# A change to a kernel

A Trainium2 kernel in raw Bass. Each change is traced through the code before it is run; then its result is given, and at the end why.

## The inputs

From the reference program:

~~~python
D_MODEL = 2048
BATCH = 1
SEQ = 256
DEPTH = 1
CTX_LEN = 256
GRID_W = 64
N_BRANCH = 4
BRANCH_W = D_MODEL // N_BRANCH
GROUP_W = 128
N_GROUPS = BRANCH_W // GROUP_W
N_IN_SLICES = 8
IN_W = N_IN_SLICES * BRANCH_W
POOL_WINDOWS = (2, 4, 8, 16)
CHUNK = 128
CONV_W = 4
LRU_C = 8.0
NA_HEADS = N_GROUPS
NA_HEAD_DIM = GROUP_W
NA_WIN_R = 8
NA_WIN_C = 16
D_FF = -(-(8 * D_MODEL) // (3 * 256)) * 256
EPS = 1e-6
NEG_INF = -1e30
kernel_name = "hybrid_pool_sgu_rglru_natten_gated_merge"
_drawn_inputs = setup_inputs
def setup_inputs(seed: int = 0) -> dict:
    key = jax.random.key(seed)
    ks = jax.random.split(key, 32)
    f32 = jnp.float32
    D = D_MODEL
    def nrm(k, shape, std):
        return jax.random.normal(k, shape, f32) * std
    a_c = jax.random.uniform(ks[21], (DEPTH, 2, BRANCH_W), f32, 0.9, 0.999)
    a_base = a_c ** (1.0 / LRU_C)
    return {
        "x": nrm(ks[0], (BATCH, SEQ, D), 1.0),
        "c": nrm(ks[1], (BATCH, D), 1.0),
        "ctx": nrm(ks[2], (BATCH, CTX_LEN, D), 1.0),
        "c_ctx": nrm(ks[3], (D,), 1.0),
        "w_mod": nrm(ks[4], (DEPTH, D, 6 * D), 0.5 * D ** -0.5),
        "b_mod": nrm(ks[5], (DEPTH, 6 * D), 0.02),
        "g_mix": 1.0 + nrm(ks[6], (DEPTH, D), 0.02),
        "g_ffn": 1.0 + nrm(ks[7], (DEPTH, D), 0.02),
        "g_final": 1.0 + nrm(ks[8], (D,), 0.02),
        "w_in": nrm(ks[9], (DEPTH, D, IN_W), D ** -0.5),
        "w_pool": nrm(ks[10], (DEPTH, N_GROUPS, GROUP_W, GROUP_W), GROUP_W ** -0.5),
        "pool_scale": 1.0 + nrm(ks[11], (DEPTH, BRANCH_W), 0.1),
        "gmlp_ln_g": 1.0 + nrm(ks[12], (DEPTH, BRANCH_W), 0.02),
        "w_sp": nrm(ks[13], (DEPTH, N_GROUPS, CHUNK, CHUNK), CHUNK ** -0.5),
        "b_sp": 1.0 + nrm(ks[14], (DEPTH, N_GROUPS, CHUNK), 0.1),
        "conv_w": nrm(ks[15], (DEPTH, CONV_W, BRANCH_W), CONV_W ** -0.5),
        "conv_b": nrm(ks[16], (DEPTH, BRANCH_W), 0.02),
        "w_rg": nrm(ks[17], (DEPTH, 2, N_GROUPS, GROUP_W, GROUP_W), GROUP_W ** -0.5),
        "b_rg": nrm(ks[18], (DEPTH, 2, BRANCH_W), 0.1),
        "w_ig": nrm(ks[19], (DEPTH, 2, N_GROUPS, GROUP_W, GROUP_W), GROUP_W ** -0.5),
        "b_ig": nrm(ks[20], (DEPTH, 2, BRANCH_W), 0.1),
        "lru_lam": jnp.log(a_base) - jnp.log1p(-a_base),
        "rpb": nrm(ks[22], (DEPTH, NA_HEADS, 2 * NA_WIN_R - 1, 2 * NA_WIN_C - 1), 0.1),
        "w_branch": nrm(ks[23], (DEPTH, N_BRANCH, BRANCH_W, D), BRANCH_W ** -0.5),
        "w_gate": nrm(ks[24], (DEPTH, D, N_BRANCH, D), D ** -0.5),
        "w_out": nrm(ks[25], (DEPTH, D, D), D ** -0.5),
        "w_ffn_gate": nrm(ks[26], (DEPTH, D, D_FF), D ** -0.5),
        "w_ffn_up": nrm(ks[27], (DEPTH, D, D_FF), D ** -0.5),
        "w_ffn_down": nrm(ks[28], (DEPTH, D_FF, D), D_FF ** -0.5),
    }
def setup_inputs(seed=0):
    import zlib
    import numpy as np
    out = dict(_drawn_inputs(seed))
    spreads = {}
    factors = {'g_mix': 5.79,
     'g_ffn': 33.597,
     'g_final': 23.021,
     'pool_scale': 14.576,
     'gmlp_ln_g': 67.16,
     'b_sp': 14.015,
     'b_rg': 23.971,
     'b_ig': 20.673,
     'rpb': 200.0,
     'conv_b': 10.387}
    for name, (base, spread) in spreads.items():
        noise = np.random.default_rng([zlib.crc32(name.encode()), seed]).standard_normal(out[name].shape)
        drawn = base * np.exp(spread * noise) if base else spread * noise
        out[name] = __import__('jax').numpy.asarray(drawn.astype(out[name].dtype))
    for name, factor in factors.items():
        out[name] = (out[name] * factor).astype(out[name].dtype)
    return out
~~~

## The kernel

This version passes the check below. Parts that the changes do not touch are left out, as marked.

~~~python
from contextlib import ExitStack
import numpy as np
import concourse.bass as bass
from concourse import mybir
F32 = mybir.dt.float32
F32R = mybir.dt.float32r
ALU = mybir.AluOpType
ACT = mybir.ActivationFunctionType
AX_X = mybir.AxisListType.X
P = 128
D = 2048
T = 256
KT = D // P
BW = 512
# ... lines 15 to 18 left out
RING = 4
PC = 2 * BW
# ... lines 21 to 45 left out
BLK = NB * 8 + NB * 2
OUT0 = MIX0 + 4 * BLK
FFN0 = OUT0 + 4 * 8
# ... lines 49 to 54 left out
PA_BMOD, PA_GMIX, PA_GFFN = 0, 96, 112
PB_PS, PB_CW, PB_CB, PB_BR, PB_BI, PB_LAM = 0, 4, 20, 24, 32, 40
# ... lines 57 to 65 left out
class Own:
    def __init__(self, eng, sem):
        self.eng, self.sem, self.n, self.i, self.per = eng, sem, 0, None, 0
    def did(self, ins):
        ins.then_inc(self.sem, 1)
        self.n += 1
        return ins
    def wait(self, back=0):
        n = self.n - back
        self.eng.wait_ge(self.sem, n if self.i is None else n + self.i * self.per)
# ... lines 76 to 82 left out
def build(nc, x, c, ctx, c_ctx, w_mod, b_mod, g_mix, g_ffn, g_final, w_in, w_pool, pool_scale,
# ... lines 84 to 86 left out
    with ctxs:
# ... lines 88 to 92 left out
        HI = sb("HI", [P, RING, PC], F32R)
        LO = sb("LO", [P, RING, PC], F32R)
        H = sb("H", [P, 2, KT, 2, T], F32R)
        HX = H[:, 1, :, :, :]
# ... lines 97 to 100 left out
        CST = sb("CST", [P, CST_N])
        IDENT = CST[:, 0:P]
        PA = sb("PA", [P, P])
        PB = sb("PB", [P, PB_N])
        MC1 = sb("MC1", [P, 2 * KT, 2])
        A1 = sb("A1", [P, KT, 2])
        MC2 = sb("MC2", [P, 4 * KT])
        A2 = sb("A2", [P, KT])
        EPSC = sb("EPSC", [P, 1])
        ST = sb("ST", [P, 64])
        LRC = sb("LRC", [P, 8, 8])
        MR = sb("MR", [P, 2, BW])
        ACCM = sb("ACCM", [P, 2, BW])
        ATT = sb("ATT", [P, 8704])
# ... lines 115 to 124 left out
        MG = ATT[:, 4096:8192].rearrange("p (f e) -> p f e", f=4)
# ... lines 126 to 130 left out
        BR = sb("BR", [P, 12896])
        XTOK = BR[:, 0:8192].rearrange("p (s n) -> p s n", s=4)
        MROW = BR[:, 8192:9216]
        RAWX = BR[:, 9216:12288].rearrange("p (s e) -> p s e", s=3)
        CROW = BR[0:2 * KT, 8192:8320]
        SCP = BR[:, 12288:12800].rearrange("p (k n) -> p k n", k=KT)
        PICK = BR[:, 12800:12802]
        LP = BR[:, 0:2080].rearrange("p (g s w) -> p g s w", g=G4, s=2)
        LG = BR[:, 2080:3104]
        RC = BR[:, 2080:3104].rearrange("p (g t) -> p g t", g=G4)
        U = BR[:, 3104:4128].rearrange("p (g t) -> p g t", g=G4)
        V = BR[:, 4128:5152].rearrange("p (s n) -> p s n", s=2)
        ZP = BR[:, 5152:6240].rearrange("p (g w) -> p g w", g=G4)
        Z = BR[:, 6240:7264].rearrange("p (b e) -> p b e", b=2)
        YF = BR[:, 7264:8288].rearrange("p (g t) -> p g t", g=G4)
        PR = BR[:, 6240:8288].rearrange("p (u e) -> p u e", u=4)
        SW = BR[:, 8288:11360].rearrange("p (m n) -> p m n", m=24)
        WSPT = BR[:, 11360:11872].rearrange("p (g n) -> p g n", g=G4)
        LNG = BR[:, 11872:12384]
# ... lines 150 to 156 stand in the diff
        ACCB = BR[:, 10368:11904].rearrange("p (s e) -> p s e", s=3)
        JUNK = ATT[:, 8192:8704]
        TMP = ATT[:, 7168:8192].rearrange("p (s n) -> p s n", s=2)
        DG = ATT[:, 7168:7424].rearrange("p (s n) -> p s n", s=2)
        GROW = (MR[:, 0, :], MR[:, 1, :], ACCM[:, 0, :], ACCM[:, 1, :])
        GROWS = (MR.rearrange("p s e -> p (s e)"), ACCM.rearrange("p s e -> p (s e)"))
        GFB = BR[:, 10368:12416]
# ... lines 164 to 169 stand in the diff
            slot = p % MOD_RING
            extra = (MR.rearrange("p s e -> p (s e)"), ACCM.rearrange("p s e -> p (s e)"), RAW[:, 2, :], RAW[:, 3, :])
            return RAWX[:, slot, :] if slot < 3 else extra[slot - 3]
        def flat(ap):
            return ap.rearrange("p (b e) -> p b e", b=2)
        toeplitz = nc.dram_tensor("toeplitz_rows", [NB * NDR * GRID * PITCH], F32, kind="Internal").ap()
        landed = [sem(f"piece_landed{s}") for s in range(RING)]
        mod1_landed = [sem(f"mod1_landed{s}") for s in range(MOD_RING)]
        keys_landed = [sem(f"keys_landed{s}") for s in range(2)]
        hi_done = sem("hi_done")
        lo_done = sem("lo_done")
        used = sem("piece_used")
        own_a, own_v = sem("act_own"), sem("dve_own")
        S = {}
        def s(name):
            if name not in S:
                S[name] = sem(name)
            return S[name]
# ... lines 188 to 195 left out
        def _(sp):
# ... lines 197 to 206 left out
            def piece(p, j, view, q, col):
                sp.wait_ge(lo_done, p + 1)
                sp.dma_start(RAW[:, j % RING, :].rearrange("p (t n) -> p t n", t=2),
                             view[:, q, :, bass.ds(col, BW)]).then_inc(landed[j % RING], 16)
            sp.dma_start(CROW[0:KT, :], c[0].rearrange("(a n) -> a n", n=P)).then_inc(s("crow_in"), 16)
            sp.dma_start(CROW[KT:2 * KT, :], c_ctx.rearrange("(a n) -> a n", n=P)).then_inc(s("crow_in"), 16)
            sp.dma_start(CST[:, :], cst).then_inc(s("cst_in"), 16)
            tokens = (ctx[0, 0:P, :], ctx[0, P:T, :], x[0, 0:P, :], x[0, P:T, :])
            for k in range(4):
                sp.dma_start(XTOK[:, k, :], tokens[k]).then_inc(s(f"tokens{k}"), 16)
# ... lines 217 to 249 left out
            with sp.Fori(1, FC - 1) as m:
# ... lines 251 to 253 left out
                for j in range(8):
                    sp.wait_ge(lo_done, base + 8 + j + 1)
                    sp.dma_start(RAW[:, j % RING, :].rearrange("p (t n) -> p t n", t=2),
                                 v_fd[:, bass.ds(m * 2 - 2 + j % 2, 1), :, j // 2 * BW:j // 2 * BW + BW])\
                        .then_inc(landed[j % RING], 16)
# ... lines 259 to 277 left out
        def _(pool):
# ... lines 279 to 287 left out
]
            for dst, r0, src in rows:
                n = src.shape[0]
                pool.dma_start(dst[r0:r0 + n, :], src).then_inc(s("rows_in"), 16)
# ... lines 292 to 296 left out
            pool.dma_start(toeplitz.rearrange("(r c m) -> r c m", r=NB * NDR, c=GRID),
                           RP.unsqueeze(1).to_broadcast([NB * NDR, GRID, PITCH])).then_inc(s("toeplitz_out"), 16)
            pool.wait_ge(s("h_free"), 1)
            pool.wait_ge(s("toeplitz_out"), 16)
            for half in range(2):
                for h in range(NB):
                    src = bass.AP(toeplitz.tensor, (h * NDR + 1 - half) * GRID * PITCH + GRID - 1,
                                  [[PITCH - 1, GRID], [GRID * PITCH, 6], [1, GRID]])
                    pool.dma_start(TB[half * GRID:(half + 1) * GRID, h, :, :], src).then_inc(s("tb_in"), 16)
# ... lines 306 to 309 left out
            pool.dma_start(LNG, gmlp_ln_g.to_broadcast([P, BW])).then_inc(s("small_in"), 16)
            pool.dma_start(BSP, b_sp.rearrange("a g n -> a (g n)").to_broadcast([P, BW])).then_inc(s("small_in"), 16)
            pool.dma_start(RC.rearrange("p g t -> p (g t)"), rc.rearrange("(a n) -> a n", a=1).to_broadcast([P, 4 * T]))\
                .then_inc(s("small_in"), 16)
            def mod_group(g, slots, ring, landed):
                for k in range(KT):
                    pool.wait_ge(s("mod_used"), g * KT + (k + 3 - ring))
                    pool.dma_start(slots[:, k % ring, :], w_mod[0, k * P:(k + 1) * P, bass.ds(2 * D + g * BW, BW)])\
                        .then_inc(s(f"{landed}{k % ring}"), 16)
            with pool.Fori(0, EARLY) as g:
                mod_group(g, MR, 2, "mod_landed")
            pool.wait_ge(s("branches_made"), 1)
            with pool.Fori(EARLY, 9) as g:
                mod_group(g, MR4, 4, "mod4_landed")
            for t in range(2):
                pool.dma_start(XM[:, t, :], x[0, t * P:(t + 1) * P, :]).then_inc(s("x_again"), 16)
            with pool.Fori(9, 16) as g:
# ... lines 327 to 333 stand in the diff
        @block.scalar
        def _(act):
            own = Own(act, own_a)
            def key_high(p):
                act.wait_ge(keys_landed[p % 2], 16 * (p // 2 + 1))
                act.wait_ge(used, p + 1)
                act.activation(HI[:, p % RING, :], RAW[:, p % 2, :], ACT.Copy).then_inc(hi_done, 1)
            def high(base4, j):
                act.wait_ge(landed[j % RING], base4 * 16 + 16 * (j // 4 + 1 - 16 // RING))
                act.wait_ge(used, base4 * 4 + j + 1)
                act.activation(HI[:, j % RING, :], RAW[:, j % RING, :], ACT.Copy).then_inc(hi_done, 1)
            act.wait_ge(s("consts_set"), 1)
            act.wait_ge(s("c_turned"), 1)
            act.activation(ST[:, 16:48], ps[:, 6, 0:2 * KT], ACT.Sigmoid).then_inc(s("sigc"), 1)
            def input_context(q):
# ... lines 349 to 352 left out
                for k in (2 * q, 2 * q + 1):
                    i = act.activation(XT[:, 0, k, :], XT[:, 0, k, :], ACT.Identity, scale=A1[:, k, 1:2], bias=MC1[:, k, 1:2])
                i.then_inc(s("hc_float"), 1)
            def input_high(q):
                act.wait_ge(s("hc_float"), q + 1)
                act.wait_ge(s("h_float"), q + 1)
                act.activation(H[:, :, 2 * q:2 * q + 2, 0, :], XT[:, :, 2 * q:2 * q + 2, :], ACT.Copy).then_inc(s("h_hi"), 1)
            for k in range(4):
                act.wait_ge(s(f"tokens{k}"), 16)
                act.activation(ATT[:, k * D:(k + 1) * D], XTOK[:, k, :], ACT.Square, accum_out=ST[:, k:k + 1])\
                    .then_inc(s("ssq"), 1)
            act.wait_ge(s("ssq"), 4)
            act.activation(ST[:, 4:8], ST[:, 0:4], ACT.Sqrt, bias=EPSC[:, 0:1], scale=1.0 / D).then_inc(s("rms"), 1)
            for b in range(0, 16, 2):
                act.wait_ge(s("x_turned"), b + 1)
                act.activation(XT[:, b // 8, b % 4 * 4:b % 4 * 4 + 4, b // 4 % 2 * P:b // 4 % 2 * P + P],
                               ps[:, b % 4, :].rearrange("p (k t) -> p k t", k=4), ACT.Copy).then_inc(s("xt_act"), 1)
            for q in range(4):
# ... lines 371 to 373 left out
                for part in range(2):
# ... lines 375 to 377 left out
                    act.activation(MROW[:, part * BW:(part + 1) * BW], ps[:, 6, :], ACT.Copy).then_inc(s("mrow"), 1)
# ... lines 379 to 386 left out
            def evac_win(n):
                sl = WIN_ORDER[n]
                if sl != S_LRU:
                    act.wait_ge(used, 14 + 4 if n == 0 else 8 * n + 8 + 4)
# ... lines 391 to 399 left out
                elif sl == S_LRU:
                    for g in range(G4):
                        if g < 3:
                            act.wait_ge(s("lru_slice"), g + 1)
                        else:
                            act.wait_ge(used, 8 * n + 8 + 4)
# ... lines 406 to 420 left out
            def gate(f, n, b):
                act.wait_ge(used, f * BLK + (MIX0 + 8 * n + 8 + 4))
# ... lines 423 to 428 left out
                act.activation(flat(S4[:, n, :]), pair(b), ACT.Sigmoid).then_inc(s("gate_read"), 1)
            def straight(w):
# ... lines 431 to 436 left out
                if w == 18:
# ... lines 438 to 440 left out
                    act.activation(LRC[:, 1, :], LRC[:, 0, :], ACT.Exp, scale=-1.0).then_inc(s("explam"), 1)
# ... lines 442 to 445 left out
                if w == 55:
                    act.wait_ge(s("v_stats"), 1)
                    act.activation(ST[:, 32:34], ST[:, 28:32].rearrange("p (t e) -> p t e", e=2)[:, :, 1], ACT.Sqrt,
                                   bias=EPSC[:, 0:1]).then_inc(s("v_std"), 1)
                for half, w0 in enumerate((ATT_A, ATT_B)):
                    if w == w0 + 4:
                        for u in range(4):
                            act.wait_ge(s("row_max"), 4 * half + u + 1)
                            act.activation(PR[:, u, :], ps[:, 4 + u, :], ACT.Exp, bias=ST[:, 8 + u:9 + u],
                                           accum_out=ST[:, 12 + u:13 + u]).then_inc(s("exps"), 1)
                    if w == w0 + 11:
                        for u in range(4):
                            act.wait_ge(s("p_turned"), 4 * half + u + 1)
                            if half:
                                act.wait_ge(s("att_av"), 2)
                            act.activation(PT[:, u // 2, :, u % 2 * P:u % 2 * P + P],
                                           ps[:, 4 + u, :].rearrange("p (j t) -> p j t", j=4), ACT.Copy).then_inc(s("pt"), 1)
                    if w == w0 + 16:
                        for hh in range(2):
                            act.wait_ge(s("att_av"), 2 * half + hh + 1)
                            act.wait_ge(used, 8 * 3 + 8 + 4)
                            act.activation(Y[:, 12 + 2 * half + hh, 0, :], ps[:, 4 + 2 * hh, 0:T], ACT.Copy).then_inc(s("att_hi"), 1)
                if w == SMALL_MM + 4:
                    act.wait_ge(s("pool_mm"), 1)
                    for g in range(G4):
                        act.activation(Y[:, g, 0, :], ps[:, 4 + g // 2, g % 2 * T:g % 2 * T + T], ACT.Copy,
                                       scale=PB[:, PB_PS + g:PB_PS + g + 1]).then_inc(s("pool_hi"), 1)
                if w == SMALL_MM + 5:
                    act.wait_ge(s("sgu_float"), 1)
                    act.activation(Y[:, 4:8, 0, :], YF, ACT.Copy).then_inc(s("sgu_hi"), 1)
                if w == 70:
                    act.wait_ge(s("gelu_arg"), 1)
                    act.activation(S4[:, 3, :], S4[:, 3, :], ACT.Sigmoid, scale=2.0 * (2.0 / np.pi) ** 0.5).then_inc(s("gelu_sig"), 1)
                for g in range(G4):
                    if w == LRU_AT[g] + 4:
                        for d in range(2):
# ... lines 482 to 488 left out
                            act.activation(LT[:, d, 0, :], ps[:, 4 + 2 * d, :], ACT.Sigmoid, bias=PB[:, PB_BR + col:PB_BR + col + 1]).then_inc(s("lru_r"), 1)
                            act.activation(LT[:, d, 1, :], ps[:, 5 + 2 * d, :], ACT.Sigmoid, bias=PB[:, PB_BI + col:PB_BI + col + 1]).then_inc(s("lru_i"), 1)
                    if w == LRU_AT[g] + 5:
                        for d in range(2):
# ... lines 493 to 495 left out
                            act.activation(LT[:, d, 2, :], LT[:, d, 0, :], ACT.Tanh, scale=LRC[:, 6, col:col + 1]).then_inc(s("lru_t"), 1)
                            act.activation(LT[:, d, 3, :], LT[:, d, 0, :], ACT.Exp, scale=LRC[:, 7, col:col + 1]).then_inc(s("lru_e"), 1)
                    if w == LRU_AT[g] + 8:
                        for d in range(2):
                            act.wait_ge(s("lru_w"), 2 * g + d + 1)
                            act.activation(LT[:, d, 2, :], LT[:, d, 2, :], ACT.Sqrt).then_inc(s("lru_s"), 1)
                    if w == LRU_AT[g] + 11:
                        act.wait_ge(s("lru_float"), g + 1)
                        act.activation(Y[:, 8 + g, 0, :], HS, ACT.Copy).then_inc(s("lru_hi"), 1)
                if w in (75, 83, 91, 99):
                    gate(0, (w - 75) // 8, 2 * ((w - 75) // 8 % 2))
            for w in range(16, 104):
                high((WIN0 + w) // 4, w % 4)
                straight(w)
            with act.Fori(1, 4) as f:
                for w in range(BLK):
                    high(f * (BLK // 4) + (MIX0 + w) // 4, w % 4)
# ... lines 513 to 515 left out
                    if w == MG_TURN_AT + 5:
                        act.wait_ge(s("mg_turned"), f)
                        act.activation(MG[:, bass.ds(f - 1, 1), :].rearrange("p o (b e) -> p (o b) e", b=2), pair(6), ACT.Copy)\
                            .then_inc(s("mg_set"), 1)
            def merged(f):
                src = pair(6).rearrange("p b e -> p (b e)") if f == 3 else MG[:, f, :]
                return src.rearrange("p (k t) -> p k t", k=4)
            def merged_high(f):
# ... lines 524 to 527 left out
                act.wait_ge(used, MIX0 + 3 * BLK + 32 + 4)
                act.activation(HX[:, 4 * f:4 * f + 4, 0, :], merged(f), ACT.Copy).then_inc(s("mg_hi"), 1)
            def gate1_rows(half):
                act.wait_ge(s("gate1_spread"), 1)
                act.activation(GROWS[half], pair(4 + 2 * half).rearrange("p b e -> p (b e)"), ACT.Copy).then_inc(s("gate1_rows"), 1)
            def square(n):
                act.wait_ge(s("xm_new"), n + 1)
                for t in range(2):
                    if n or t:
# ... lines 537 to 546 stand in the diff
                for j in range(8):
                    w = 8 * n + j
                    high((OUT0 + 8 * n) // 4, j)
                    if w == 5:
                        merged_high(3)
                    if w in (9, 10):
# ... lines 553 to 581 stand in the diff
                act.wait_ge(s("hid_turned"), m + 1)
                act.activation(hid[:, :, 0, :], pair(2).rearrange("p b (k t) -> p (b k) t", k=2), ACT.Copy).then_inc(s("hid_hi"), 1)
            for w in range(10, 16):
                high(FFN0 // 4, w)
                if w == 11:
                    ffn_gate(0, FFN0 + 7)
            with act.Fori(1, FC - 1) as m:
                base = LOOP0 - 24 + m * 24
                for w in range(24):
                    high((LOOP0 - 24) // 4 + m * 6, w)
# ... lines 592 to 595 left out
            for w in range(32):
                high(PRE0 // 4, w)
# ... lines 598 to 603 left out
            for i in range(8):
                n, t = i // 2, i % 2
                if i == 6:
                    act.activation(ST[:, 63:64], EPSC[:, 0:1], ACT.Sqrt)
# ... lines 608 to 610 left out
                act.activation(JUNK, XM[:, t, n * BW:(n + 1) * BW], ACT.Square,
                               accum_out=ST[:, t * 4 + n:t * 4 + n + 1]).then_inc(s("sqf"), 1)
                if n == 3:
# ... lines 614 to 618 left out
                    act.activation(OTOK[:, 0, t, :], OTOK[:, 0, t, :], ACT.Copy, scale=ST[:, 10 + t:11 + t]).then_inc(s("rows_act"), 1)
        @block.vector
        def _(dve):
            own = Own(dve, own_v)
            tt, ts, stt = dve.tensor_tensor, dve.tensor_scalar, dve.scalar_tensor_tensor
            def key_low(p):
                dve.wait_ge(hi_done, p + 1)
                tt(LO[:, p % RING, :], RAW[:, p % 2, :], HI[:, p % RING, :], ALU.subtract).then_inc(lo_done, 1)
            def low(p, j):
                dve.wait_ge(hi_done, p + 1)
                tt(LO[:, j % RING, :], RAW[:, j % RING, :], HI[:, j % RING, :], ALU.subtract).then_inc(lo_done, 1)
            dve.memset(EPSC[:, :], EPS).then_inc(lo_done, 1)
# ... lines 631 to 638 left out
            own.did(dve.reduce_sum(PICK, IDENT.rearrange("p (g j) -> p j g", g=4)[:, 0:2, :], AX_X)); own.wait()
# ... lines 640 to 646 left out
            def mod1_columns(q, part):
                dve.wait_ge(s("mod1_turned"), 2 * q + part + 1)
                rows = ps[:, 7, 64 + 16 * q + 8 * part:72 + 16 * q + 8 * part].rearrange("p (k w) -> p k w", w=2)
                k0 = (1 - part) * KT + 4 * q
                bias = PA[:, PA_BMOD + k0:PA_BMOD + k0 + 4]
                tt(MC1[:, k0:k0 + 4, :], rows, bias.unsqueeze(2).to_broadcast([P, 4, 2]), ALU.add).then_inc(s("mod1_read"), 1)
# ... lines 653 to 669 left out
            own.did(dve.reciprocal(ST[:, 4:8], ST[:, 4:8])); own.wait()
            for k in range(4):
                ts(XTOK[:, k, :], XTOK[:, k, :], ST[:, 4 + k:5 + k], None, ALU.mult).then_inc(s("rows_scaled"), 1)
# ... lines 673 to 701 left out
            def split_low(hi_sem, n, lo, src, hi_ap, done):
                dve.wait_ge(s(hi_sem), n)
                tt(lo, src, hi_ap, ALU.subtract).then_inc(s(done), 1)
# ... lines 705 to 723 left out
            def straight(w):
# ... lines 725 to 824 left out
                for g in range(G4):
# ... lines 826 to 835 left out
                    if w in (LRU_AT[g] + 9, LRU_AT[g] + 10):
                        for d in (w - LRU_AT[g] - 9,):
# ... lines 838 to 843 left out
                            else:
# ... lines 845 to 847 left out
                                dve.tensor_tensor_scan(R[:, T:2 * T][:, ::-1], EA[:, T:2 * T][:, ::-1], I[:, T:2 * T][:, ::-1],
                                                       R[:, 0:1], ALU.mult, ALU.add).then_inc(s("lru_scan"), 1)
                    if w == LRU_AT[g] + 10:
# ... lines 851 to 853 left out
                        own.did(tt(HS, LT[:, 0, 0, T:2 * T], LT[:, 1, 0, T:2 * T], ALU.add)); own.wait()
                        tt(HS, HS, LG[:, g * T:g * T + T], ALU.mult).then_inc(s("lru_float"), 1)
# ... lines 856 to 873 left out
            def merge(f, n, b):
                dve.wait_ge(used, f * BLK + (MIX0 + 34 + 2 * n + 4))
                dve.wait_ge(s("gate_read"), f * 4 + (n + 1))
                m = flat(MG[:, 3, :])
                if n == 0:
                    if not isinstance(f, int):
                        dve.wait_ge(s("mg_turned"), f)
                    tt(m, pair(b), flat(S4[:, n, :]), ALU.mult).then_inc(s("merge_read"), 1)
                    dve.wait_ge(s("merge_read"), f * 4 + (n + 1))
                    dve.memset(ST[:, 54:55], 0.0).then_inc(s("merge_add"), 1)
                else:
                    tt(flat(S4[:, n, :]), pair(b), flat(S4[:, n, :]), ALU.mult).then_inc(s("merge_read"), 1)
                    dve.wait_ge(s("merge_read"), f * 4 + (n + 1))
                    dve.wait_ge(s("merge_add"), f * 4 + n)
                    tt(m, m, flat(S4[:, n, :]), ALU.add).then_inc(s("merge_add"), 1)
# ... lines 889 to 897 left out
            dve.memset(ONES, 1.0).then_inc(s("branches_made"), 1)
# ... lines 899 to 919 left out
            def a2():
                dve.wait_ge(s("mod_read"), 12)
                stt(A2[:, :], MC2[:, 2 * KT:3 * KT], 1.0, PA[:, PA_GFFN:PA_GFFN + KT], ALU.add, ALU.mult).then_inc(s("a2"), 1)
            def gate1_spread():
                dve.wait_ge(s("mod_read"), 4)
                tt(DIAG, IDENT.unsqueeze(1).to_broadcast([P, KT, P]), MC2[:, 0:KT].unsqueeze(2).to_broadcast([P, KT, P]),
                   ALU.mult).then_inc(s("gate1_diag"), 1)
            def residual(n):
                if n == 0:
                    dve.wait_ge(s("gate1_rows"), 2)
                    dve.wait_ge(s("x_again"), 32)
                dve.wait_ge(used, OUT0 + 8 * n + 8 + 4)
                own.did(tt(TMP, pair(2 * (n % 2)), GROW[n].unsqueeze(1).to_broadcast([P, 2, BW]), ALU.mult)); own.wait()
                xm = XM[:, :, n * BW:(n + 1) * BW]
                tt(xm, xm, TMP, ALU.add).then_inc(s("xm_new"), 1)
            merged_low(0)
            for n in range(4):
                for j in range(8):
                    low(OUT0 + 8 * n + j, j)
# ... lines 939 to 945 left out
                    if 8 * n + j == 17:
                        mod_columns(10, 6)
                    if 8 <= 8 * n + j < 24:
                        mod_tile(11, 8 * n + j - 8, ACCB[:, 0, :])
                    if 8 * n + j == 31:
                        mod_columns(11, 6)
                    if n and j == 3:
                        residual(n - 1)
# ... lines 954 to 987 stand in the diff
            def hidden(m, last):
                dve.wait_ge(used, last + 1 + 4)
                dve.wait_ge(s("ffn_gate_read"), m + 1)
                tt(flat(HD), pair(2), flat(TG), ALU.mult).then_inc(s("hid_float"), 1)
            def hidden_low(m, hid=HID):
                dve.wait_ge(s("hid_hi"), m + 1)
                tt(hid[:, :, 1, :], pair(2).rearrange("p b (k t) -> p (b k) t", k=2), hid[:, :, 0, :], ALU.subtract)\
                    .then_inc(s("hid_lo"), 1)
            def down(m, n, last):
# ... lines 997 to 1003 stand in the diff
            def chunk(m, mod):
                base = LOOP0 - 24 + m * 24
                for w in range(24):
                    low(base + w, w)
                    if mod and w >= 8:
                        mod_tile(m + 11, w - 8, ACCG[:, bass.ds(m - 1, 1), :].rearrange("p o n -> p (o n)"))
                    if w == 3:
                        hidden(m - 1, base - 1)
# ... lines 1012 to 1022 left out
            def gate2_rows(half):
                dve.wait_ge(s("bias_in"), 32)
                dve.wait_ge(s("gate2_spread"), half + 1)
                own.did(tt(GROWS[half], pair(4 + 2 * half).rearrange("p b e -> p (b e)"), GROWS[half], ALU.add))
                own.wait()
                dve.memset(ST[:, 60 + half:61 + half], 0.0).then_inc(s("gate2_rows"), 1)
            def final_add(n):
                acc = ACC[:, n, :].rearrange("p (s e) -> p s e", s=2)
                xm = XM[:, :, n * BW:(n + 1) * BW]
                own.did(tt(acc, acc, GROW[n].unsqueeze(1).to_broadcast([P, 2, BW]), ALU.mult)); own.wait()
                own.did(tt(xm, xm, acc, ALU.add)); own.wait()
            def final_down(n):
                dve.wait_ge(used, PRE0 + 16 + 2 * ENDING.index((FC - 1, n)) + 2 + 4)
                xm = XM[:, :, n * BW:(n + 1) * BW]
                own.did(tt(TMP, pair(4 + 2 * (n % 2)), GROW[n].unsqueeze(1).to_broadcast([P, 2, BW]), ALU.mult)); own.wait()
                tt(xm, xm, TMP, ALU.add).then_inc(s("xf_new"), 1)
# ... lines 1039 to 1066 left out
            def last_rows(t):
                if t == 0:
                    dve.wait_ge(s("last_half"), 1)
                else:
                    dve.wait_ge(used, PRE0 + 32 + 4)
                xm = XM[:, t, 3 * BW:4 * BW]
                own.did(tt(TMP[:, t, :], ps[:, 6 + t, :], GROW[3], ALU.mult)); own.wait()
                tt(xm, xm, TMP[:, t, :], ALU.add).then_inc(s("xf_new"), 1)
                dve.wait_ge(s("xf_new"), 4 + t)
                tt(OTOK[:, 3, t, :], xm, GFB[:, 3 * BW:4 * BW], ALU.mult).then_inc(s("y_new"), 1)
                dve.wait_ge(s("sqf"), 7 + t)
                dve.reduce_sum(ST[:, 8 + t:9 + t], ST[:, 4 * t:4 * t + 4], AX_X).then_inc(s("sum_f"), 1)
                dve.wait_ge(s("rms3"), t + 1)
                dve.reciprocal(ST[:, 10 + t:11 + t], ST[:, 10 + t:11 + t]).then_inc(s("rstd3"), 1)
                dve.wait_ge(s("rstd3"), t + 1)
                dve.wait_ge(s("y_new"), 4 + t)
                for n in (1, 2, 3):
                    ts(OTOK[:, n, t, :], OTOK[:, n, t, :], ST[:, 10 + t:11 + t], None, ALU.mult).then_inc(s("rows_dve"), 1)
# ... lines 1085 to 1087 left out
        def _(pe):
            mm = pe.matmul
            def turn(o, src, start=True):
                n = src.shape[0]
                return mm(o, src, IDENT[0:n, 0:n], start=start, stop=True, is_transpose=True, skip_group_check=True)
            def rows3(o, wh, wl, xh, xl, first, last):
                mm(o, wh, xh, start=first, stop=False, skip_group_check=True)
                mm(o, wh, xl, start=False, stop=False, skip_group_check=True)
                return mm(o, wl, xh, start=False, stop=last, skip_group_check=True)
            def ready(p):
                pe.wait_ge(lo_done, p + 1 + 4)
# ... lines 1099 to 1101 left out
            def piece(p, j, moving, outs, k0, first, last):
                ready(p)
                for t in range(2):
                    xh, xl = moving(k0 + t)
# ... lines 1106 to 1109 left out
            def piece_rows(p, j, lhs, outs, k0, first, last):
                ready(p)
                for t in range(2):
                    wh, wl = HI[:, j % RING, t * BW:(t + 1) * BW], LO[:, j % RING, t * BW:(t + 1) * BW]
                    for q, o in enumerate(outs):
                        xh, xl = lhs(k0 + t, q)
# ... lines 1116 to 1229 left out
            def straight(w):
# ... lines 1231 to 1241 left out
                for half, w0 in enumerate((ATT_A, ATT_B)):
                    if w == w0:
# ... lines 1244 to 1248 left out
                        for u in range(4):
# ... lines 1250 to 1252 left out
                            mm(o[:, T:2 * T], IDENT, TB[:, h, 2 - 2 * t:6 - 2 * t, :], start=False, stop=True,
                               skip_group_check=True).then_inc(s("scores"), 1)
# ... lines 1255 to 1294 left out
            def values_first(p):
                ready(p)
                for t in range(2):
                    wh, wl = HI[:, p % RING, t * BW:(t + 1) * BW], LO[:, p % RING, t * BW:(t + 1) * BW]
# ... lines 1299 to 1303 left out
            def lru_piece(p, j):
# ... lines 1305 to 1310 left out
                i.then_inc(used, 1)
            def pool_first(p):
# ... lines 1313 to 1319 left out
                i.then_inc(used, 1)
            for n, sl in enumerate(WIN_ORDER):
# ... lines 1322 to 1330 left out
                for j in range(8):
                    p = WIN0 + 8 * n + j
                    k0, first, last = 2 * j, j == 0, j == 7
# ... lines 1334 to 1347 left out
            def tokens_of(src):
                return lambda k, q: (src[:, k, 0, q * P:q * P + P], src[:, k, 1, q * P:q * P + P])
# ... lines 1350 to 1382 left out
            with pe.Fori(1, 4) as f:
                base = MIX0 + f * BLK
                for n in range(NB):
# ... lines 1386 to 1389 left out
                    for w in gate_group(base, n):
# ... lines 1391 to 1393 left out
                        if w in MOD_TURN_AT:
                            i = MOD_TURN_AT.index(w) - 1
                            pe.wait_ge(s("mod_read"), f * 3 + (i - 1))
                            mod_turn(f * 3 + (i - 1), ACCB[:, i % 3, :], 4)
                for n in range(NB):
                    if n < 2:
                        pe.wait_ge(s("gate_read"), f * 4 + (3 + n))
                    else:
                        pe.wait_ge(s("merge_read"), f * 4 + (n - 1))
                    branch_group(base, n)
            def gate1_spread():
                pe.wait_ge(s("gate1_diag"), 1)
                pe.wait_ge(s("mg_lo"), 4)
                pe.wait_ge(s("mod_read"), 10)
# ... lines 1408 to 1434 stand in the diff
                    if 8 * n + j == 2:
                        pe.wait_ge(s("mg_set"), 4)
                        merged_turn(3)
                    if 8 * n + j == 6:
                        gate1_spread()
                    if 8 * n + j == 12:
# ... lines 1441 to 1459 stand in the diff
                    piece_rows(p + j, 2 * i + j, tokens_of(hid), row_banks(4 + 2 * (n % 2)), 2 * j, first and j == 0, last and j == 1)
            def hidden_turn(m):
                pe.wait_ge(s("hid_float"), m + 1)
                for k in range(4):
                    for t in range(2):
                        i = turn(ps[:, 2 + k // 2, k % 2 * T + t * P:k % 2 * T + t * P + P],
                                 HD[:, t * BW + k * P:t * BW + (k + 1) * P], start=k % 2 + t == 0)
                i.then_inc(s("hid_turned"), 1)
            def gate_pieces(m, base):
                pe.wait_ge(s("ffn_gate_read"), m)
                for j in range(8):
                    piece_rows(base + j, j, tokens_of(HX), row_banks(0), 2 * j, j == 0, j == 7)
                    if j == 1:
                        hidden_turn(m - 1)
            def up_pieces(m, base):
                pe.wait_ge(s("hid_lo"), m)
                for j in range(8):
                    piece_rows(base + j, j, tokens_of(HX), row_banks(2), 2 * j, j == 0, j == 7)
# ... lines 1478 to 1486 left out
            pe.wait_ge(s("mod_used"), 16 * KT + 2)
# ... lines 1488 to 1493 left out
            def ending_half(i, q):
                m, n = ENDING[i]
                hid = HIDL if m == FC - 1 else HID
                for j in range(2):
                    p = PRE0 + 16 + 2 * i + j
                    ready(p)
                    for t in range(2):
                        k, slot = 2 * j + t, (2 * i + j) % RING
                        xh, xl = tokens_of(hid)(k, q)
                        wh, wl = HI[:, slot, t * BW:(t + 1) * BW], LO[:, slot, t * BW:(t + 1) * BW]
                        d = rows3(ps[:, 6 + q, :], xh, xl, wh, wl, i == 6 and k == 0, i == 7 and k == 3)
                    if q:
                        d.then_inc(used, 1)
# ... lines 1507 to 1552 left out
~~~

## The check

Each version is built for the chip and then run in the instruction-level simulator with its race detector on. The run must end, and the outputs must be finite and agree with the reference within bounds. A version can fail by a data race, a semaphore race, a deadlock, NaN or inf, wrong values, a read of memory that it has not written, or a refusal by the build. The simulator fills memory that was never written with NaN and refuses most reads of bytes that still belong to an earlier tile.

## Change 1, to the kernel above

~~~diff
--- before.py
+++ after.py
@@ -150,7 +150,7 @@
         BSP = BR[:, 12384:12896]
         HS = BR[:, 11360:11616]
         XM = BR[:, 0:4096].rearrange("p (s n) -> p s n", s=2)
-        XMT = BR[:, 4096:8192].rearrange("p (k t) -> p k t", k=KT)
+        HF = BR[:, 4096:8192].rearrange("p (k t) -> p k t", k=KT)
         DIAG = BR[:, 4096:6144].rearrange("p (k n) -> p k n", k=KT)
         ACCG = BR[:, 4096:6144].rearrange("p (m n) -> p m n", m=4)
         MR4 = BR[:, 8192:10240].rearrange("p (s e) -> p s e", s=4)
@@ -164,6 +164,11 @@
         ONES = BR[:, 10240:10240 + P]
         OTOK = ATT[:, 0:4096].rearrange("p (n s e) -> p n s e", n=4, s=2)
         ps = ctxs.enter_context(nc.psum_tensor("ps", [P, 8, BW], F32))
+        def h2_unit(u):
+            b, w = 4 + u // 2 % 2 * 2, P if u < 8 else T
+            a = u % 2 * w
+            q, tokens = (u % 4, slice(u // 4 * P, u // 4 * P + P)) if u < 8 else (u - 4, slice(0, T))
+            return q, tokens, ps[:, b, a:a + w], ps[:, b + 1, a:a + w]
         def pair(b):
             return ps[:, b:b + 2, :]
         def mod_raw(p):
@@ -327,7 +332,7 @@
                 mod_group(g, MR4, 4, "mod4_landed")
             pool.wait_ge(s("mod_read"), 12)
             pool.dma_start(GFB, g_final.rearrange("(a n) -> a n", a=1).to_broadcast([P, D])).then_inc(s("gfb_in"), 16)
-            pool.wait_ge(s("xm_new"), 4)
+            pool.wait_ge(s("xm_new"), 5)
             for half in range(2):
                 pool.dma_start(GROWS[half], b_mod[:, 5 * D + half * 2 * BW:5 * D + (half + 1) * 2 * BW].to_broadcast([P, 2 * BW]))\
                     .then_inc(s("bias_in"), 16)
@@ -537,10 +542,6 @@
                         act.wait_ge(s("sq"), 2 * n + t)
                     act.activation(JUNK, XM[:, t, n * BW:(n + 1) * BW], ACT.Square,
                                    accum_out=ST[:, 16 + 4 * t + n:17 + 4 * t + n]).then_inc(s("sq"), 1)
-            def x_columns(n):
-                act.wait_ge(s("xm_turned"), n + 1)
-                act.activation(XMT[:, 4 * n:4 * n + 4, :].rearrange("p k t -> p (k t)"),
-                               pair(4 + 2 * (n % 2)).rearrange("p b e -> p (b e)"), ACT.Copy).then_inc(s("xmt_set"), 1)
             for f in range(3):
                 merged_high(f)
             for n in range(4):
@@ -553,29 +554,44 @@
                         gate1_rows(w - 9)
                     if n and j == 6:
                         square(n - 1)
-                    if n and j == 7:
-                        x_columns(n - 1)
+            def square_last(t):
+                act.wait_ge(s("xm_new"), 4 + t)
+                act.wait_ge(s("sq"), 6 + t)
+                act.activation(JUNK, XM[:, t, 3 * BW:4 * BW], ACT.Square, accum_out=ST[:, 19 + 4 * t:20 + 4 * t]).then_inc(s("sq"), 1)
+            def root(t):
+                act.wait_ge(s("sum_2"), t + 1)
+                act.activation(ST[:, 24 + t:25 + t], ST[:, 24 + t:25 + t], ACT.Sqrt, bias=EPSC[:, 0:1], scale=1.0 / D)\
+                    .then_inc(s("rms2"), 1)
+            def h2_high(u):
+                q, tokens, even, _ = h2_unit(u)
+                act.wait_ge(s("h2_turned"), u // 2 + 1)
+                k = 2 * q
+                act.activation(HF[:, k, tokens], even, ACT.Identity, scale=A2[:, k:k + 1], bias=MC2[:, KT + k:KT + k + 1])                    .then_inc(s("h2_even"), 1)
+                act.wait_ge(s("h2_even"), u + 1)
+                act.wait_ge(s("h2_odd"), u + 1)
+                act.activation(HX[:, k:k + 2, 0, tokens], HF[:, k:k + 2, tokens], ACT.Copy).then_inc(s("h2_hi"), 1)
             high(FFN0 // 4, 0)
             high(FFN0 // 4, 1)
             act.activation(ST[:, 62:63], EPSC[:, 0:1], ACT.Sqrt)
-            square(3)
-            act.wait_ge(s("sum_2"), 1)
-            act.activation(ST[:, 24:26], ST[:, 24:26], ACT.Sqrt, bias=EPSC[:, 0:1], scale=1.0 / D).then_inc(s("rms2"), 1)
-            for q in range(8):
-                b = MG[:, q // 2, q % 2 * 512:q % 2 * 512 + 512]
-                act.wait_ge(s("h2_scaled"), q + 1)
-                for t in range(2):
-                    k = 2 * q + t
-                    i = act.activation(b[:, t * T:t * T + T], b[:, t * T:t * T + T], ACT.Identity, bias=MC2[:, KT + k:KT + k + 1])
-                i.then_inc(s("h2_float"), 1)
-                act.wait_ge(s("h2_float"), q + 1)
-                act.activation(HX[:, 2 * q:2 * q + 2, 0, :], flat(b), ACT.Copy).then_inc(s("h2_hi"), 1)
-                high(FFN0 // 4, q + 2)
+            square_last(0)
+            root(0)
+            high(FFN0 // 4, 2)
+            act.wait_ge(s("a2"), 1)
+            h2_high(0)
+            high(FFN0 // 4, 3)
+            h2_high(1)
+            h2_high(2)
+            square_last(1)
+            h2_high(3)
+            root(1)
+            h2_high(4)
+            h2_high(5)
+            for w in range(4, 10):
+                high(FFN0 // 4, w)
+                h2_high(w + 2)
             def ffn_gate(m, last):
                 act.wait_ge(used, last + 1 + 4)
-                if isinstance(m, int) and m == 0:
-                    act.wait_ge(s("h2_lo"), 8)
-                else:
+                if not (isinstance(m, int) and m == 0):
                     act.wait_ge(s("ffn_gate_read"), m)
                 act.activation(flat(SG), pair(0), ACT.Sigmoid).then_inc(s("ffn_sig"), 1)
             def hidden_high(m, hid=HID):
@@ -954,34 +970,60 @@
                     if n == 2 and j >= 4:
                         dve.memset(ACC[:, j - 4, :], 0.0).then_inc(s("down_read"), 1)
             a2()
+            dve.wait_ge(s("a2"), 1)
+            def last_scaled(t):
+                if t == 0:
+                    dve.wait_ge(s("out_half"), 1)
+                else:
+                    dve.wait_ge(used, OUT0 + 32 + 4)
+                own.did(tt(TMP[:, t, :], ps[:, 2 + t, :], GROW[3], ALU.mult))
+            def last_added(t):
+                own.wait()
+                xm = XM[:, t, 3 * BW:4 * BW]
+                tt(xm, xm, TMP[:, t, :], ALU.add).then_inc(s("xm_new"), 1)
+            def squares_summed(t):
+                dve.wait_ge(s("sq"), 7 + t)
+                dve.reduce_sum(ST[:, 24 + t:25 + t], ST[:, 16 + 4 * t:20 + 4 * t], AX_X).then_inc(s("sum_2"), 1)
+            def rstd_diagonal(t):
+                dve.wait_ge(s("rms2"), t + 1)
+                own.did(dve.reciprocal(ST[:, 24 + t:25 + t], ST[:, 24 + t:25 + t])); own.wait()
+                ts(DG[:, t, :], IDENT, ST[:, 24 + t:25 + t], None, ALU.mult).then_inc(s("rstd_diag"), 1)
+            def h2_odd(u):
+                q, tokens, _, odd = h2_unit(u)
+                dve.wait_ge(s("h2_turned"), u // 2 + 1)
+                k = 2 * q + 1
+                ts(HF[:, k, tokens], odd, A2[:, k:k + 1], MC2[:, KT + k:KT + k + 1], ALU.mult, ALU.add).then_inc(s("h2_odd"), 1)
+            def h2_low(u):
+                q, tokens, _, _ = h2_unit(u)
+                split_low("h2_hi", u + 1, HX[:, 2 * q:2 * q + 2, 1, tokens], HF[:, 2 * q:2 * q + 2, tokens],
+                          HX[:, 2 * q:2 * q + 2, 0, tokens], "h2_lo")
             low(FFN0, 0)
             low(FFN0 + 1, 1)
-            residual(3)
-            dve.wait_ge(s("a2"), 1)
-            dve.wait_ge(s("sq"), 8)
-            dve.reduce_sum(ST[:, 24:26], ST[:, 16:24].rearrange("p (t n) -> p t n", t=2), AX_X).then_inc(s("sum_2"), 1)
-            dve.wait_ge(s("xm_turned"), 4)
-            own.did(dve.tensor_copy(XMT[:, 12:16, :].rearrange("p k t -> p (k t)"), pair(6).rearrange("p b e -> p (b e)")))
-            dve.wait_ge(s("rms2"), 1)
-            own.did(dve.reciprocal(ST[:, 24:26], ST[:, 24:26])); own.wait()
-            tt(DG, IDENT.unsqueeze(1).to_broadcast([P, 2, P]), ST[:, 24:26].unsqueeze(2).to_broadcast([P, 2, P]),
-               ALU.mult).then_inc(s("rstd_diag"), 1)
-            dve.wait_ge(s("xmt_set"), 3)
-            dve.wait_ge(s("rstd_spread"), 1)
-            RSTD = ps[:, 4, 0:T]
-            def h2_low(q):
-                split_low("h2_hi", q + 1, HX[:, 2 * q:2 * q + 2, 1, :], flat(MG[:, q // 2, q % 2 * 512:q % 2 * 512 + 512]),
-                          HX[:, 2 * q:2 * q + 2, 0, :], "h2_lo")
-            for q in range(8):
-                for t in range(2):
-                    k = 2 * q + t
-                    i = stt(MG[:, q // 2, (q % 2 * 2 + t) * T:(q % 2 * 2 + t + 1) * T], XMT[:, k, :], A2[:, k:k + 1], RSTD,
-                            ALU.mult, ALU.mult)
-                i.then_inc(s("h2_scaled"), 1)
-                if q:
-                    h2_low(q - 1)
-                    low(FFN0 + q + 1, q + 1)
-            h2_low(7)
+            last_scaled(0)
+            last_added(0)
+            squares_summed(0)
+            rstd_diagonal(0)
+            h2_odd(0)
+            low(FFN0 + 2, 2)
+            h2_low(0)
+            h2_odd(1)
+            h2_odd(2)
+            last_scaled(1)
+            h2_low(1)
+            last_added(1)
+            h2_low(2)
+            h2_odd(3)
+            low(FFN0 + 3, 3)
+            squares_summed(1)
+            h2_low(3)
+            rstd_diagonal(1)
+            for u in (4, 5):
+                h2_odd(u)
+                h2_low(u)
+            for w in range(4, 10):
+                h2_odd(w + 2)
+                low(FFN0 + w, w)
+                h2_low(w + 2)
             def ffn_gated(m):
                 dve.wait_ge(s("ffn_sig"), m + 1)
                 tt(flat(TG), pair(0), flat(SG), ALU.mult).then_inc(s("ffn_gate_read"), 1)
@@ -997,7 +1039,7 @@
                 dve.wait_ge(used, last + 1 + 4)
                 dve.wait_ge(s("down_read"), m * 4 + (n + 1))
                 tt(flat(ACC[:, n, :]), pair(4 + 2 * (n % 2)), flat(ACC[:, n, :]), ALU.add).then_inc(s("down_read"), 1)
-            for w in range(9, 16):
+            for w in range(10, 16):
                 low(FFN0 + w, w)
                 if w == 12:
                     ffn_gated(0)
@@ -1408,27 +1450,38 @@
                 for n in range(4):
                     i = mm(ps[:, 4 + n, :], ONES, DIAG[:, 4 * n:4 * n + 4, :], start=True, stop=True)
                 i.then_inc(s("gate1_spread"), 1)
-            def xm_turn(n):
-                pe.wait_ge(s("xm_new"), n + 1)
-                if n < 2:
-                    pe.wait_ge(s("gate1_rows"), 2)
+            def row_pass(p, j, lhs, q, o, k0, first, last):
+                ready(p)
+                for t in range(2):
+                    wh, wl = HI[:, j % RING, t * BW:(t + 1) * BW], LO[:, j % RING, t * BW:(t + 1) * BW]
+                    xh, xl = lhs(k0 + t, q)
+                    i = rows3(o, xh, xl, wh, wl, first and t == 0, last and t == 1)
+                if q:
+                    i.then_inc(used, 1)
+                return i
+            def h2_turn(group):
+                if group < 4:
+                    pe.wait_ge(s("rstd_diag"), group // 2 + 1)
+                if group < 2:
+                    pe.wait_ge(s("mod_read"), 12)
                 else:
-                    pe.wait_ge(s("xmt_set"), n - 1)
-                if n == 1:
-                    pe.wait_ge(s("mod_read"), 11)
-                if n == 3:
-                    pe.wait_ge(s("mod_read"), 12)
-                for k in range(4):
-                    for t in range(2):
-                        i = turn(ps[:, 4 + 2 * (n % 2) + k // 2, k % 2 * T + t * P:k % 2 * T + t * P + P],
-                                 XM[:, t, (4 * n + k) * P:(4 * n + k + 1) * P], start=k % 2 + t == 0)
-                i.then_inc(s("xm_turned"), 1)
+                    pe.wait_ge(s("h2_lo"), 2 * group - 2)
+                pairs = (group % 2 * 2, group % 2 * 2 + 1) if group < 4 else (2 * group - 4, 2 * group - 3)
+                for odd in range(2):
+                    at = 0
+                    for q in pairs:
+                        for half in (group // 2,) if group < 4 else range(2):
+                            a = (2 * q + odd) * P
+                            i = mm(ps[:, 4 + group % 2 * 2 + odd, at:at + P], XM[:, half, a:a + P], DG[:, half, :],
+                                   start=at == 0, stop=True, skip_group_check=True)
+                            at += P
+                i.then_inc(s("h2_turned"), 1)
             for n in range(4):
                 if n < 2:
                     pe.wait_ge(s("merge_read"), 15 + n)
                 else:
                     pe.wait_ge(s("xm_new"), n - 1)
-                for j in range(8):
+                for j in range(8 if n < 3 else 6):
                     if n == 0 and j % 2 == 0:
                         pe.wait_ge(s("mg_lo"), j // 2 + 1)
                     piece_rows(OUT0 + 8 * n + j, j, tokens_of(HX), row_banks(2 * (n % 2)), 2 * j, j == 0, j == 7)
@@ -1441,19 +1494,30 @@
                         pe.wait_ge(s("gate1_rows"), 2)
                         mod_turn(10, ACCB[:, 2, :], 6)
                     if 8 * n + j == 27:
-                        pe.wait_ge(s("xmt_set"), 2)
+                        pe.wait_ge(s("mod_read"), 11)
                         mod_turn(11, ACCB[:, 0, :], 6)
-                    if n and j == 3:
-                        xm_turn(n - 1)
-            xm_turn(3)
-            pe.wait_ge(s("xmt_set"), 3)
-            pe.wait_ge(s("rstd_diag"), 1)
-            mm(ps[:, 4, 0:T], ONES, DG, start=True, stop=True).then_inc(s("rstd_spread"), 1)
-            for w in range(16):
+            for q in range(2):
+                for j in (6, 7):
+                    i = row_pass(OUT0 + 24 + j, j, tokens_of(HX), q, ps[:, 2 + q, :], 2 * j, False, j == 7)
+                if q == 0:
+                    i.then_inc(s("out_half"), 1)
+            h2_turn(0)
+            h2_turn(1)
+            for q in range(2):
+                for w in range(4):
+                    pe.wait_ge(s("h2_lo"), 4 * q + w + 1)
+                    row_pass(FFN0 + w, w, tokens_of(HX), q, ps[:, q, :], 2 * w, w == 0, False)
+                    if q and w == 1:
+                        h2_turn(4)
+                if q == 0:
+                    h2_turn(2)
+                    h2_turn(3)
+            h2_turn(5)
+            for w in range(4, 16):
                 if w < 8:
-                    pe.wait_ge(s("h2_lo"), w + 1)
-                if w == 0:
-                    pe.wait_ge(s("xm_new"), 4)
+                    pe.wait_ge(s("h2_lo"), w + 5)
+                if w == 8:
+                    pe.wait_ge(s("xm_new"), 5)
                 piece_rows(FFN0 + w, w, tokens_of(HX), row_banks(2 * (w // 8)), w % 8 * 2, w % 8 == 0, w % 8 == 7)
             def down_group(p, i, n, hid=HID, first=True, last=True):
                 for j in range(2):
~~~

### Trace

1. Hunks in order.
 - `XMT` becomes `HF`, the same bytes BR[4096:8192]. `h2_unit(u)` is new (banks 4 to 7).
 - Pool waits for `xm_new` 5 instead of 4 before it overwrites `GROWS`.
 - ACT: `x_columns` goes. `square_last`, `root` and `h2_high` arrive; `high` of pieces FFN0+0..9 is reordered; the `h2_lo` 8 wait leaves `ffn_gate(0)`.
 - DVE: `residual(3)`, the RSTD spread and the `MG` scaling go. `last_scaled`, `last_added`, `squares_summed`, `rstd_diagonal`, `h2_odd` and `h2_low` arrive (TMP, DG, HF, HX, ST 16..25).
 - PE: `xm_turn` and `rstd_spread` go. `row_pass` and `h2_turn` arrive; OUT pieces 30, 31 and FFN pieces 0..3 run once per token half; `mod_turn(11)` waits on `mod_read` 11.

2. Do the indices of `h2_unit` and `h2_turn` agree? Group 0 takes q 0,1 with half 0 and writes banks 4 (even) and 5 (odd) at 0 and 128; units 0,1 give b=4, a=0,128. Group 3 takes q 2,3, half 1, banks 6,7; units 6,7 give q 2,3, tokens 128:256, b=6. Group 5 takes q 6,7 and both halves at 0,128,256,384 in banks 6,7; units 10,11 give q=6,7, w=256, a=0,256. The product `XM[:, half, a:a+P]` transposed times `DG[:, half, :]` is x times rstd, feature by token. ACT and DVE then apply `A2` and `MC2[KT+k]`. The mapping is right.

3. Accumulate bits: `start=at == 0` clears the bank, later segments lie in columns whose bits are clear and overwrite, as the Trainium skill's PSUM page states. In the split OUT piece, `first` is False for j=6,7, so bits from j=0 stay. In FFN, w=0 with t=0 starts bank 0 for q=0 and bank 1 for q=1; pieces 4..7 through `piece_rows` have first False. Sums stay whole.

4. Who still reads banks 4 to 7 when they are rewritten? Group 0 and 1 wait `mod_read` 12, after `mod_turn(11)` was read; the `gate1_rows` 2 wait stands before `mod_turn(10)`. Group 2 waits `h2_lo` 2, group 3 waits 4, group 4 waits 6, group 5 waits 8. Each `h2_lo` follows `h2_hi`, which follows `h2_even` and `h2_odd`, the two PSUM reads. ACT reads only b and DVE only b+1, so they meet in no bank.

5. Banks 0 to 3. `out_half` comes from the last bank 2 matmul of q=0; DVE reads bank 2 while PE writes bank 3. `last_scaled(1)` waits `used` OUT0+36, all 32 OUT pieces with the offset of 4, before bank 3 is read. FFN bank 0 was last read by `residual(2)`; PE's `h2_lo` 1 follows it through `xm_new`, `sq`, `rstd_diag`. FFN w=8 into banks 2,3 waits `xm_new` 5, and `last_added(1)` follows its read by `own.wait()`. No collision.

6. Is HX overwritten while OUT still reads merged values? `h2_high(0)` waits `h2_turned` 1, issued by PE after both OUT passes of `row_pass`. Matmuls complete in program order by the TensorE page of the Trainium skill. Units 4..7 write tokens 128:256 while pass q=0 reads 0:128, and units 8..11 write k from 8 up. Reads: q=1, w=3 waits `h2_lo` 8, unit 7; w=7 waits 12, unit 11.

7. TMP and DG share ATT from 7168: TMP[0] is 7168:7680, TMP[1] 7680:8192, DG[0] 7168:7296, DG[1] 7296:7424. DG[0] is written after `rms2` 1, which follows `sum_2`, `sq` 7 and `xm_new` 4, the completion of the TMP[0] read. `last_scaled(1)` touches only TMP[1]. DG[1] is disjoint from what groups 0,1 read. `last_scaled(0)` overwrites what `residual(2)` read on the same engine, with `xm_new` 3 already drawn upon by intervening DVE instructions such as `low`.

8. Statistics. `sq` is 6 after squares 0..2, then 7 and 8. `squares_summed(0)` reads ST 16..19 after 7; t=1 reads 20..23 after 8. ST 24 and 25 go DVE, ACT, DVE by `sum_2` and `rms2`. XM half 0 is complete at `rstd_diag` 1, half 1 at 2; groups 4 and 5 come after groups that waited for 2.

9. Ring and deadlock. `high` of w waits `used` FFN0+w+1, meaning piece w-4 is used.
 - Start: ACT does high 0, 1, square 0, root 0, high 2, `h2_high(0)`. High 2 needs piece OUT0+30, which PE frees without waiting on h2. DVE reaches `rstd_diagonal(0)` and `h2_odd(0)`; PE does `h2_turn(0)`. Then high 3 needs OUT0+31, also freed.
 - Middle: ACT `h2_high(2)` needs `h2_odd` 3; DVE gives it before `last_scaled(1)`. `square_last(1)` needs `xm_new` 5; DVE reaches it after `h2_low(1)`. DVE `h2_low(2)` needs `h2_hi` 3, already given. `h2_odd(3)` then `low(FFN0+3)`, `sq` 8, `h2_hi` 4, `rms2` 2 each have their producer ahead.
 - PE q=0 needs `h2_lo` 4 and lo of piece 3: both precede `rstd_diagonal(1)`. Then groups 2,3 and units 4,5. q=1, w=0 needs `h2_lo` 5, frees piece 0, and high 4 goes on.
 - Later: high 6 needs piece 2, which needs `h2_lo` 7 from unit 6 at w=4. High 7 needs `h2_lo` 8 from w=5. High 8 needs piece 4, `h2_lo` 9, from unit 8 at w=6; unit 8 needs group 4, issued after `h2_lo` 6. High 9 needs `h2_lo` 10, from w=7. Unit 10 needs group 5, issued after `h2_lo` 8.
 The chain ends; `low` on DVE matches, and its last loop starts at 10.

10. `row_pass` increments `used` only for q=1, once per piece, so counts agree with 32 OUT and 16 FFN pieces. The slots hold pieces 0..3 exactly for both passes, as piece 4 cannot enter before piece 0 is freed.

11. HF bytes: DIAG's PE reads precede `h2_turned`. ACCG is written in chunks on DVE after `h2_low(11)`, which waited `h2_hi` 12. The removed `h2_lo` 8 of `ffn_gate(0)` is covered: `used` FFN0+12 requires PE w=7, hence `h2_lo` 12. The locations of SG, TG and HD are left out; this wait covers HF, and DG by PE order.

12. Constants: `a2` follows `mod_read` 12, and ACT and DVE both wait `a2` 1, which covers A2 and MC2. `mod_turn(11)` with `mod_read` 11 replaces a bank guard: group 10 was read at DVE step 17. GROWS is refilled after `xm_new` 5, after the last GROW[3] read.

13. Operands: fp32 SBUF matmul inputs, one PSUM input per DVE instruction, scalars as [P,1]; legal. RAW within ACT on HF is closed by `h2_even`.

14. Every new count met its producer. The riskiest access is `h2_turn(2)` rewriting banks 4,5, closed by `pe.wait_ge(s("h2_lo"), 2 * group - 2)`; next is the ring held across two passes, traced free of a cycle. The forecast is that the check passes.

Verdict before the run: it passes the check (chance of passing: 88 in 100).

### Result

The version passed the check. It also gave the right result on a Trainium2 chip.

## Why change 1 passed

A near version failed with a data race:

~~~text
PsumBankConflict: PSUM bank conflict (core 0): DVE READ(ps) and the earlier PE WRITE(ps) both use PSUM bank 4, partitions 0-31, and nothing orders them: the earlier instruction is PE instruction #4159 and engine DVE is only synchronized with PE instructions through #4157.
Prior Instruction I-8547 :  PE Matmult out=[dt.float32@ps_set+2432:[[4096, 128], [1, 128]]] in=[dt.float32@ATT_set+7168:[[8704, 128], [1, 128]], dt.float32@BR_set+384:[[12896, 128], [1, 128]]] start_tensor_calc=False stop_tensor_calc=True tile_size=(128, 128) tile_position=(0, 0)  update:S[h2_turned]++1
[cut]
~~~

From that version to this one:

~~~diff
--- before.py
+++ after.py
@@ -166,12 +166,8 @@
         ps = ctxs.enter_context(nc.psum_tensor("ps", [P, 8, BW], F32))
         def h2_unit(u):
-            if u < 8:
-                q, half = u % 4, slice(u // 4 * P, u // 4 * P + P)
-                ins = [ps[:, 4 + 2 * (u // 4) + k // 4, k % 4 * P:k % 4 * P + P] for k in (2 * q, 2 * q + 1)]
-            else:
-                q, half = u - 4, slice(0, T)
-                both_halves = ps[:, 4:8, :].rearrange("p (h b) e -> p h b e", h=2)
-                ins = [both_halves[:, :, k // 4, k % 4 * P:k % 4 * P + P] for k in (2 * q - 8, 2 * q - 7)]
-            return q, half, ins
+            b, w = 4 + u // 2 % 2 * 2, P if u < 8 else T
+            a = u % 2 * w
+            q, tokens = (u % 4, slice(u // 4 * P, u // 4 * P + P)) if u < 8 else (u - 4, slice(0, T))
+            return q, tokens, ps[:, b, a:a + w], ps[:, b + 1, a:a + w]
         def pair(b):
             return ps[:, b:b + 2, :]
@@ -568,12 +564,11 @@
                     .then_inc(s("rms2"), 1)
             def h2_high(u):
-                q, half, ins = h2_unit(u)
-                act.wait_ge(s("h2_turned"), u + 1 if u < 8 else u + 5)
+                q, tokens, even, _ = h2_unit(u)
+                act.wait_ge(s("h2_turned"), u // 2 + 1)
                 k = 2 * q
-                dst = HF[:, k, half] if u < 8 else HF[:, k, :].rearrange("p (h t) -> p h t", h=2)
-                act.activation(dst, ins[0], ACT.Identity, scale=A2[:, k:k + 1], bias=MC2[:, KT + k:KT + k + 1]).then_inc(s("h2_even"), 1)
+                act.activation(HF[:, k, tokens], even, ACT.Identity, scale=A2[:, k:k + 1], bias=MC2[:, KT + k:KT + k + 1])                    .then_inc(s("h2_even"), 1)
                 act.wait_ge(s("h2_even"), u + 1)
                 act.wait_ge(s("h2_odd"), u + 1)
-                act.activation(HX[:, k:k + 2, 0, half], HF[:, k:k + 2, half], ACT.Copy).then_inc(s("h2_hi"), 1)
+                act.activation(HX[:, k:k + 2, 0, tokens], HF[:, k:k + 2, tokens], ACT.Copy).then_inc(s("h2_hi"), 1)
             high(FFN0 // 4, 0)
             high(FFN0 // 4, 1)
@@ -995,12 +990,12 @@
                 ts(DG[:, t, :], IDENT, ST[:, 24 + t:25 + t], None, ALU.mult).then_inc(s("rstd_diag"), 1)
             def h2_odd(u):
-                q, half, ins = h2_unit(u)
-                dve.wait_ge(s("h2_turned"), u + 1 if u < 8 else u + 5)
+                q, tokens, _, odd = h2_unit(u)
+                dve.wait_ge(s("h2_turned"), u // 2 + 1)
                 k = 2 * q + 1
-                dst = HF[:, k, half] if u < 8 else HF[:, k, :].rearrange("p (h t) -> p h t", h=2)
-                ts(dst, ins[1], A2[:, k:k + 1], MC2[:, KT + k:KT + k + 1], ALU.mult, ALU.add).then_inc(s("h2_odd"), 1)
+                ts(HF[:, k, tokens], odd, A2[:, k:k + 1], MC2[:, KT + k:KT + k + 1], ALU.mult, ALU.add).then_inc(s("h2_odd"), 1)
             def h2_low(u):
-                q, half, ins = h2_unit(u)
-                split_low("h2_hi", u + 1, HX[:, 2 * q:2 * q + 2, 1, half], HF[:, 2 * q:2 * q + 2, half], HX[:, 2 * q:2 * q + 2, 0, half], "h2_lo")
+                q, tokens, _, _ = h2_unit(u)
+                split_low("h2_hi", u + 1, HX[:, 2 * q:2 * q + 2, 1, tokens], HF[:, 2 * q:2 * q + 2, tokens],
+                          HX[:, 2 * q:2 * q + 2, 0, tokens], "h2_lo")
             low(FFN0, 0)
             low(FFN0 + 1, 1)
@@ -1465,17 +1460,21 @@
                     i.then_inc(used, 1)
                 return i
-            def h2_turn(half, k0):
-                if k0 == 0:
-                    pe.wait_ge(s("rstd_diag"), half + 1)
-                    if half == 0:
-                        pe.wait_ge(s("mod_read"), 12)
+            def h2_turn(group):
+                if group < 4:
+                    pe.wait_ge(s("rstd_diag"), group // 2 + 1)
+                if group < 2:
+                    pe.wait_ge(s("mod_read"), 12)
                 else:
-                    pe.wait_ge(s("h2_lo"), 4 + 4 * half)
-                for k in range(8):
-                    a = (k0 + k) * P
-                    i = mm(ps[:, 4 + 2 * half + k // 4, k % 4 * P:k % 4 * P + P], XM[:, half, a:a + P], DG[:, half, :],
-                           start=k % 4 == 0, stop=True, skip_group_check=True)
-                    if k % 2:
-                        i.then_inc(s("h2_turned"), 1)
+                    pe.wait_ge(s("h2_lo"), 2 * group - 2)
+                pairs = (group % 2 * 2, group % 2 * 2 + 1) if group < 4 else (2 * group - 4, 2 * group - 3)
+                for odd in range(2):
+                    at = 0
+                    for q in pairs:
+                        for half in (group // 2,) if group < 4 else range(2):
+                            a = (2 * q + odd) * P
+                            i = mm(ps[:, 4 + group % 2 * 2 + odd, at:at + P], XM[:, half, a:a + P], DG[:, half, :],
+                                   start=at == 0, stop=True, skip_group_check=True)
+                            at += P
+                i.then_inc(s("h2_turned"), 1)
             for n in range(4):
                 if n < 2:
@@ -1503,14 +1502,16 @@
                 if q == 0:
                     i.then_inc(s("out_half"), 1)
-            h2_turn(0, 0)
+            h2_turn(0)
+            h2_turn(1)
             for q in range(2):
                 for w in range(4):
                     pe.wait_ge(s("h2_lo"), 4 * q + w + 1)
                     row_pass(FFN0 + w, w, tokens_of(HX), q, ps[:, q, :], 2 * w, w == 0, False)
-                    if q and w == 0:
-                        h2_turn(0, 8)
+                    if q and w == 1:
+                        h2_turn(4)
                 if q == 0:
-                    h2_turn(1, 0)
-            h2_turn(1, 8)
+                    h2_turn(2)
+                    h2_turn(3)
+            h2_turn(5)
             for w in range(4, 16):
                 if w < 8:
~~~

The change could most easily break in PSUM banks 4 to 7, where PE writes small tiles that ACT and DVE drain. In `h2_turn(group)` the line `i.then_inc(s("h2_turned"), 1)` stands after all the loops, so a reader passes only when all four 128-column matmuls of groups 0 to 3, or all eight of groups 4 and 5, are complete. `h2_unit` gives ACT bank `b` and DVE bank `b + 1`. Reuse of the banks waits for `2 * group - 2` of `h2_lo`.

The near version incremented at `if k % 2`, with k 0 to 3 all in bank 4. The message shows this. Offset 2432 is 2048 + 384, and BR offset 384 is 3 * 128, so instruction #4159 is the k=3 matmul. DVE was ordered only through #4157, which by that count is k=1, the end of unit 0. Its read was likely unit 0's `h2_odd`. There ACT and DVE also read one bank for the same unit; no message shows that pair.

The rule comes from the message and from the skill's PSUM page: two engines must be ordered per bank and quadrant, even at disjoint columns.

The trace in hindsight. The forecast was right. Step 4 carried most of it: the split of ACT and DVE by bank, and the `h2_lo` waits of 2, 4, 6 and 8, recounted as correct. It did not state the point on which the near version failed: that one increment follows every matmul of a group. Step 14 put the risk in reuse by `h2_turn(2)`.

Step 7 is false in "drawn upon by intervening DVE instructions such as `low`": `low` waits on `hi_done`, and `xm_new` 3 reaches DVE through ACT's order after `square(2)`; DVE's own wait on `a2` 1 covers that read too.

Step 11 rests partly on left-out lines for SG, TG and HD. The passed run settles that doubt and step 9's deadlock question for the simulator; the chip result was also right.

To carry over. When PE fills a PSUM bank in several matmuls and another engine drains parts of it, check that the count the reader waits for is reached only after the last matmul into that bank, or that PE waits for the reader before it writes the bank again, and that two draining engines not ordered with each other use different banks or quadrants.
